# A change to a kernel

A Trainium2 kernel in Tile for eight cores. Each change is traced through the code before it is run; then its result is given, and at the end why.

## The inputs

From the reference program:

~~~python
D_MODEL = 2048
BATCH = 1
SEQ = 512
DEPTH = 1
GRID_W = 64
CTX_LEN = 256
MLA_HEADS = 8
MLA_NOPE = 128
MLA_ROPE = 64
MLA_QK_DIM = MLA_NOPE + MLA_ROPE
MLA_V = 128
MLA_Q_RANK = 512
MLA_KV_RANK = 256
NA_HEADS = 8
NA_HEAD_DIM = 128
NA_KH = 8
NA_KW = 16
MLA_OUT = MLA_HEADS * MLA_V
NA_WIDTH = NA_HEADS * NA_HEAD_DIM
MIX_WIDTH = MLA_OUT + NA_WIDTH
IN_MLA = MLA_Q_RANK + MLA_KV_RANK + MLA_ROPE
IN_WIDTH = IN_MLA + 3 * NA_WIDTH
N_EXPERTS = 16
EC_CAPACITY_FACTOR = 2
D_EXPERT = 1024
ROPE_THETA = 10000.0
EPS = 1e-6
Q_BLOCK = 128
N_MOD = 6
MLA_SCALE = MLA_QK_DIM ** -0.5
NA_SCALE = NA_HEAD_DIM ** -0.5
kernel_name = "hybrid_mla_natten_ec_moe_dit"
_drawn_inputs = setup_float32
def setup_float32(seed: int = 0) -> dict:
    key = jax.random.key(0)
    ks = jax.random.split(key, 32)
    f32 = jnp.float32
    D = D_MODEL
    def nrm(k, shape, scale):
        return jax.random.normal(k, shape, f32) * scale
    def gain(k, shape):
        return 1.0 + 0.02 * jax.random.normal(k, shape, f32)
    return {
        "x": nrm(ks[0], (BATCH, SEQ, D), 1.0),
        "c": nrm(ks[1], (BATCH, D), 1.0),
        "ctx": nrm(ks[2], (BATCH, CTX_LEN, D), 1.0),
        "c_ctx": nrm(ks[3], (D,), 1.0),
        "w_mod": nrm(ks[4], (DEPTH, D, N_MOD * D), 0.5 * D ** -0.5),
        "b_mod": nrm(ks[5], (DEPTH, N_MOD * D), 0.01),
        "g_norm1": gain(ks[6], (DEPTH, D)),
        "w_in": nrm(ks[7], (DEPTH, D, IN_WIDTH), D ** -0.5),
        "g_qa": gain(ks[8], (DEPTH, MLA_Q_RANK)),
        "w_qb": nrm(ks[9], (DEPTH, MLA_Q_RANK, MLA_HEADS * MLA_QK_DIM), MLA_Q_RANK ** -0.5),
        "g_kva": gain(ks[10], (DEPTH, MLA_KV_RANK)),
        "w_kvb": nrm(ks[11], (DEPTH, MLA_KV_RANK, MLA_HEADS * (MLA_NOPE + MLA_V)), MLA_KV_RANK ** -0.5),
        "g_q_mla": gain(ks[12], (DEPTH, MLA_QK_DIM)),
        "g_k_mla": gain(ks[13], (DEPTH, MLA_QK_DIM)),
        "g_q_na": gain(ks[14], (DEPTH, NA_HEAD_DIM)),
        "g_k_na": gain(ks[15], (DEPTH, NA_HEAD_DIM)),
        "rpb_na": nrm(ks[16], (DEPTH, NA_HEADS, 2 * NA_KH - 1, 2 * NA_KW - 1), 0.1),
        "g_out_mla": gain(ks[17], (DEPTH, MLA_OUT)),
        "g_out_na": gain(ks[18], (DEPTH, NA_WIDTH)),
        "w_out": nrm(ks[19], (DEPTH, MIX_WIDTH, D), MIX_WIDTH ** -0.5),
        "g_norm2": gain(ks[20], (DEPTH, D)),
        "w_router": nrm(ks[21], (DEPTH, D, N_EXPERTS), D ** -0.5),
        "w_gate": nrm(ks[22], (DEPTH, N_EXPERTS, D, D_EXPERT), D ** -0.5),
        "w_up": nrm(ks[23], (DEPTH, N_EXPERTS, D, D_EXPERT), D ** -0.5),
        "w_down": nrm(ks[24], (DEPTH, N_EXPERTS, D_EXPERT, D), D_EXPERT ** -0.5),
    }
def setup_float32(seed=0):
    import zlib
    import numpy as np
    out = dict(_drawn_inputs(seed))
    spreads = {}
    factors = {'b_mod': 3.359,
     'g_norm1': 8.0,
     'g_qa': 8.0,
     'g_kva': 8.0,
     'g_q_mla': 8.0,
     'g_k_mla': 8.0,
     'g_q_na': 8.0,
     'g_k_na': 8.0,
     'rpb_na': 8.0,
     'g_out_mla': 8.0,
     'g_out_na': 8.0,
     'g_norm2': 8.0}
    for name, (base, spread) in spreads.items():
        noise = np.random.default_rng([zlib.crc32(name.encode()), seed]).standard_normal(out[name].shape)
        drawn = base * np.exp(spread * noise) if base else spread * noise
        out[name] = __import__('jax').numpy.asarray(drawn.astype(out[name].dtype))
    for name, factor in factors.items():
        out[name] = (out[name] * factor).astype(out[name].dtype)
    return out
def setup_inputs():
    return {k: jnp.asarray(v).astype(jnp.bfloat16) for k, v in setup_float32(0).items()}
~~~

## The kernel

This version passes the check below. Parts that the changes do not touch are left out, as marked.

~~~python
import numpy as np
import ml_dtypes
import concourse.bass as bass
from concourse import mybir
from concourse.replica_groups import get_cc_xor_peer_info
BF = mybir.dt.bfloat16
H = mybir.dt.float16
F32 = mybir.dt.float32
A = mybir.AluOpType
AF = mybir.ActivationFunctionType
AX = mybir.AxisListType.X
EPS = 1e-6
ALL = ("core_a", "core_b", "hbm")
GRP = [list(range(8))]
def input_shard_spec():
    return {
        "w_qb": (None, None, ALL),
        "w_kvb": (None, None, ALL),
        "rpb_na": (None, ALL, None, None),
        "g_out_mla": (None, ALL),
        "g_out_na": (None, ALL),
        "w_out": (None, None, ALL),
# ... lines 23 to 37 left out
    def ab(fn, sign):
        a = np.where(isrow, fn(ar) * sign, 0.0)
        b = np.where(isrow, 0.0, fn(ac) * sign)
        return np.concatenate([a, b], axis=1)
# ... lines 42 to 48 left out
    rq, cq = p // 16, p % 16
# ... lines 50 to 61 left out
    selm = np.zeros((8, 128, 2, 16), np.float32)
# ... lines 63 to 68 left out
class _Mem:
    SIZE = {BF: 2, H: 2, F32: 4}
    def __init__(self, pool, total):
        self.pool, self.holes, self.used = pool, [(0, total)], {}
    def alloc(self, shape, dt, name, top=False):
# ... lines 74 to 84 left out
        t = self.pool.tile(shape, dt, name=name, offset=off)
        self.used[t.tensor.name] = (off, off + n)
        return t
    def fits(self, n, spare=0):
        return any(b - a >= n for a, b in self.holes) and sum(b - a for a, b in self.holes) >= n + spare
    def free(self, *tiles):
        for t in tiles:
            self.holes.append(self.used.pop(t.tensor.name))
        self.holes.sort()
        out = []
        for a, b in self.holes:
            if out and out[-1][1] == a:
                out[-1] = (out[-1][0], b)
            else:
                out.append((a, b))
        self.holes = out
def kernel(tc, ins, outs):
    nc = tc.nc
    out = outs[0]
    rope_d, mask_d, selm_d = [nc.inline_tensor(a, name=n) for a, n in zip(_tables(), ("ropec", "maskc", "selmc"))]
    pid = nc.sync.partition_id()
    x, ctx, w_in, w_mod = ins["x"], ins["ctx"], ins["w_in"], ins["w_mod"]
    sync_dep = mybir.DependencyInfo(mybir.DependencyClass.Sync, mybir.DependencyReason.DATA)
    with tc.sbuf_pool(name="all", bufs=1, reuse_waits="tile") as G, tc.tile_pool(name="dram", bufs=1, space=bass.MemoryType.DRAM) as DR, tc.psum_pool(name="ps", bufs=1) as PS:
        mem = _Mem(G, 206 * 1024)
        gt, free = mem.alloc, mem.free
        def b1(dt=F32, n=512):
            return PS.tile([128, n], dt, name="b1", tag="b1", bufs=2)
        def bl(dt=F32, n=512):
            return PS.tile([128, n], dt, name="bl", tag="bl", bufs=2)
        def b2(n=1024):
            return PS.tile([128, n], F32, name="b2", tag="b2", bufs=2)
        def after(ins_, dep):
            tc.add_manual_dep(ins_.ins, dep.ins.name, sync_dep, reason="order of the loads")
            return ins_
        line = []
        def queue(d):
            if len(line) >= 4:
                after(d, line[-4])
            line.append(d)
            return d
# ... lines 126 to 144 left out
        ropec = gt([128, 216], F32, "ropec_s")
# ... lines 146 to 156 left out
        def load_mod(ch, t, k0, k1):
            return nc.sync.dma_start(out=t[:, k0:k1, :], in_=w_mod[0, 128 * k0:128 * k1, bass.ds(pid * 256 + 2048 * ch, 256)].rearrange("(k p) c -> p k c", p=128))
# ... lines 159 to 162 left out
        def load_wi(i, k0=0, k1=16):
            off = (0, 832, 832 + 1024, 832 + 2048)[i]
            return nc.sync.dma_start(out=wi[:, k0:k1, 128 * i:128 * i + 128], in_=w_in[0, 128 * k0:128 * k1, bass.ds(pid * 128 + off, 128)].rearrange("(k p) c -> p k c", p=128))
# ... lines 166 to 179 left out
        padd = DR.tile([15, 64], BF, name="padd")
# ... lines 181 to 184 left out
        idh = gt([128, 128], H, "idh")
# ... lines 186 to 188 left out
        ones_b = gt([128, 128], BF, "ones_b")
# ... lines 190 to 208 left out
        eps_c, eps2_c, ls192, ls128, zero_c = (cst[:, i:i + 1] for i in range(5))
# ... lines 210 to 214 left out
        free(tid, tdx, tcol)
        def rsq(o, i, scale, eps, lbias, tmp):
            nc.scalar.activation(tmp, i, AF.Ln, bias=eps, scale=scale)
            nc.scalar.activation(o, tmp, AF.Exp, bias=lbias, scale=-0.5)
# ... lines 219 to 221 left out
        selm = gt([128, 2, 16], F32, "selm")
        x_own = gt([128, 4, 256], BF, "x_own")
        wr = gt([128, 2, 16], BF, "wr")
        gate1 = gt([128, 256], F32, "gate1")
        sh2 = gt([128, 256], F32, "sh2")
        a2 = gt([128, 256], F32, "a2")
        gate2 = gt([128, 256], F32, "gate2")
        qa_c, kva_c = colB[:, 16:20], colB[:, 20:22]
        gqn, gkn, gqr, gkr, gqna, gkna, gom, gon = (colB[:, i:i + 1] for i in range(22, 30))
        experts = []
        pend = [("w_gate", j, c) if i == 0 else ("w_up", j, c) for j in range(2) for c in range(4) for i in range(2)]
        pend += [("w_down", j, c) for c in range(4) for j in range(2)]
        pend = [(*e, h_) for e in pend for h_ in range(4)]
        loaded = {}
        def prefetch(n, spare=0):
            print("PF", len(pend), sum(b - a for a, b in mem.holes))
            for _ in range(n):
                if not pend or not mem.fits(2048, spare):
                    return
                nm, j, c, h_ = pend.pop(0)
                if nm == "w_down":
                    t = gt([128, 2, 512], BF, f"e_{nm}{j}{c}{h_}", top=True)
                    src = ins[nm][0, j, 256 * h_:256 * h_ + 256, 512 * c:512 * c + 512]
                else:
                    t = gt([128, 4, 256], BF, f"e_{nm}{j}{c}{h_}", top=True)
                    src = ins[nm][0, j, 512 * h_:512 * h_ + 512, 256 * c:256 * c + 256]
                queue(nc.sync.dma_start(out=t[:], in_=src.rearrange("(k p) f -> p k f", p=128)))
                loaded.setdefault((nm, j, c), []).append(t)
        with tc.collective(replica_groups=GRP, shared_outs=[t[:] for t in shared], sems=len(shared)) as cc:
            sems = {t.tensor.name: s for t, s in zip(shared, cc.sems)}
            def bcast(dst, src, **kw):
                s = sems[dst.tensor.name]
                cc.remote_dma_broadcast_einops(dst[:], src, remote_sem=s, **kw)
                trig = cc.last_trigger
                cc.wait_inc(s, 16, acquire=[dst[:]])
                return trig
            sc = gt([128, 32], H, "sc")
            pt = b1(BF, 128)
            nc.tensor.transpose(pt[:, 0:32], prmA[0:32, :], idb[0:32, 0:32])
            sil = nc.scalar.activation(sc[:], pt[:, 0:32], AF.Silu)
            pre = nc.scalar.preload_act_table_set("natural_log_exp_and_others")
            after(pre, sil)
            scr = gt([96, 2048], BF, "scr")
            rst = gt([128, 4], F32, "rst")
            sqx = nc.scalar.activation(scr[:], xt[:], AF.Square, accum_out=rst[0:96, 0:1])
            after(sqx, pre)
            rsq(rst[0:96, 2:3], rst[0:96, 0:1], 1.0 / 2048, eps_c[0:96], zero_c[0:96], rst[0:96, 1:2])
            dg = gt([96, 96], H, "dg")
            nc.vector.tensor_scalar(dg[:], idh[0:96, 0:96], rst[0:96, 2:3], None, A.mult)
            pm = [b2(), b2()]
            mods = []
            for k0 in (0, 8):
                for ch in range(2):
                    for t in range(2):
                        mods.append(None)
                        for k in range(k0, k0 + 8):
                            mm = nc.tensor.matmul(pm[ch][:, 512 * t:512 * t + 2], wm[ch][:, k, 128 * t:128 * t + 128], sc[:, k::16], start=k == 0, stop=k == 15)
                        mods[-1] = mm
            pt = b1(BF, 128)
            nc.tensor.transpose(pt[:], prmA[:], idb[:])
            nc.vector.tensor_copy(colA[:], pt[:])
            modp = gt([128, 8], F32, "modp")
            for ch in range(2):
                nc.vector.tensor_tensor(out=modp[:, 4 * ch:4 * ch + 4].rearrange("p (t l) -> p t l", l=2), in0=pm[ch][:].rearrange("p (t l) -> p t l", t=2)[:, :, 0:2], in1=colA[:, 32 + 2 * ch:34 + 2 * ch].unsqueeze(2).to_broadcast([128, 2, 2]), op=A.add)
            t_mod = bcast(every_mod, modp[:], repeat="R p f -> S p R f")
            after(load_wi(2, 0, 8), mods[-1])
            free(*wm)
            a1 = gt([128, 16, 2], F32, "a1")
            sh1 = gt([128, 16, 2], F32, "sh1")
            ev = every_mod[:].rearrange("p r (c t l) -> p r c t l", c=2, t=2)
            for l in range(2):
                nc.vector.tensor_copy(sh1[:, :, l].rearrange("p (r t) -> p r t", t=2), ev[:, :, 0, :, l])
                nc.vector.scalar_tensor_tensor(out=a1[:, :, l].rearrange("p (r t) -> p r t", t=2), in0=ev[:, :, 1, :, l], scalar=1.0, in1=colA[:, 36:52].rearrange("p (r t) -> p r t", t=2), op0=A.add, op1=A.mult)
            hx = gt([128, 16, 96], H, "hx")
            hf = gt([128, 16, 96], F32, "hf")
            t_h = []
            for q in range(4):
                tl = b1(F32, 384)
                for k in range(4):
                    kk = 4 * q + k
                    nc.tensor.matmul(tl[:, 96 * k:96 * k + 96], xt[:, 128 * kk:128 * kk + 128], dg[:], start=True, stop=True)
                tv = tl[:].rearrange("p (k t) -> p k t", k=4)
                ks = slice(4 * q, 4 * q + 4)
                for l, (u, v) in enumerate(((0, 64), (64, 96))):
                    nc.vector.tensor_tensor(out=hf[:, ks, u:v], in0=tv[:, :, u:v], in1=a1[:, ks, l:l + 1].to_broadcast([128, 4, v - u]), op=A.mult)
                    nc.vector.tensor_tensor(out=hx[:, ks, u:v], in0=hf[:, ks, u:v], in1=sh1[:, ks, l:l + 1].to_broadcast([128, 4, v - u]), op=A.add)
                t_h.append(bcast(every_h[q], hx[:, ks, :], repeat="R p k f -> S p R k f"))
            free(xt, scr, hf, dg, hx, prmA, idi, ddt)
            after(load_wi(2, 8, 16), t_h[2])
            pt = b1(BF, 128)
            nc.tensor.transpose(pt[:], prmB[:], idb[:])
            nc.vector.tensor_copy(colB[:], pt[:])
            nc.vector.tensor_copy(colB[64:96, 24:26], colB[32:64, 24:26])
            nc.vector.tensor_copy(colB[96:128, 24:26], colB[0:32, 24:26])
            free(prmB)
            def hl(k):
                return every_h[k // 4][:, :, k % 4, 0:64].rearrange("p r (b c) -> p b r c", c=16)
            def hc(k):
                return every_h[k // 4][:, :, k % 4, 64:96]
            bias3 = gt([128, 8, 48], BF, "bias3")
            pa = padd[:]
            for r in range(8):
                src = bass.AP(tensor=pa.tensor, offset=pa.offset + r * 64, ap=[[1, 16], [64, 8], [1, 48]])
                nc.sync.dma_start(out=bias3[16 * r:16 * r + 16, :, :], in_=src)
            pp, pk, pq = b2(768), b2(768), bl()
            def proj(dst, w0, k, with_ctx):
                mm = nc.tensor.matmul(dst[:, 0:512].rearrange("p (b r c) -> p b r c", b=4, r=8), wi[:, k, w0:w0 + 128], hl(k), start=k == 0, stop=k == 15)
                if with_ctx:
                    mm2 = nc.tensor.matmul(dst[:, 512:768].rearrange("p (r c) -> p r c", r=8), wi[:, k, w0:w0 + 128], hc(k), start=k == 0, stop=k == 15)
                    return mm, mm2
            for q in range(4):
                for k in range(4 * q, 4 * q + 4):
                    lastp = proj(pp, 0, k, True)[1]
                if q == 0:
                    for k in range(3):
                        for mm_ in proj(pk, 256, k, True):
                            after(mm_, lastp)
            p_own = gt([128, 768], H, "p_own")
            p_cp = nc.vector.tensor_copy(p_own[:, 0:512], pp[:, 0:512])
            nc.scalar.copy(p_own[:, 512:768], pp[:, 512:768])
            t_p = bcast(every_p, p_own[:], repeat="R p f -> S p R f")
            with tc.issue_after(p_cp.ins):
                wq = gt([128, 4, 256], H, "wq")
                wkv = gt([128, 2, 256], H, "wkv")
                for k in range(4):
                    g = qa_c[:, k:k + 1]
                    nc.vector.tensor_scalar(wq[:, k, 0:192], wq_s[:, k, :], g, None, A.mult)
                    nc.vector.tensor_scalar(wq[:, k, 192:224], wq_s[:, k, 160:192], g, None, A.mult)
                    nc.vector.tensor_scalar(wq[:, k, 224:256], wq_s[:, k, 128:160], g, None, A.mult)
                for k in range(2):
                    nc.vector.tensor_scalar(wkv[:, k, :], wkv_s[:, k, :], kva_c[:, k:k + 1], None, A.mult)
                tq = gt([128, 512], F32, "tq")
                tk1 = gt([128, 512], F32, "tk1")
                tk2 = gt([128, 512], F32, "tk2")
                for i, (t, gcol) in enumerate(((tq, gqr), (tk1, gkr), (tk2, gkr))):
                    o = 72 * i
                    t4 = t[:].rearrange("p (b r c) -> p b r c", b=4, r=8)
                    for b in range(4):
                        nc.vector.tensor_tensor(out=t4[:, b], in0=ropec[:, o:o + 8].unsqueeze(2).to_broadcast([128, 8, 16]), in1=ropec[:, o + 8 + 16 * b:o + 24 + 16 * b].unsqueeze(1).to_broadcast([128, 8, 16]), op=A.add)
                    nc.vector.tensor_scalar(t[:], t[:], gcol, None, A.mult)
                gqk = gt([128, 1], F32, "gqk")
                nc.vector.tensor_tensor(out=gqk[:], in0=gqn, in1=gkn, op=A.mult)
                nab = gt([128, 1280], BF, "nab")
                col = 0
                for b in range(4):
                    d0, d1 = (0 if b else 1), (3 if b < 3 else 2)
                    n = (d1 - d0) * 128
                    nc.vector.tensor_tensor(out=nab[:, col:col + n].rearrange("p (d r c) -> p d r c", r=8, c=16), in0=maskt[:, col:col + n].rearrange("p (d r c) -> p d r c", r=8, c=16), in1=bias3[:].rearrange("p r (d c) -> p d r c", c=16)[:, d0:d1], op=A.add)
                    col += n
                free(wq_s, wkv_s, maskt, bias3, padt)
            def later_mod(chs):
                for ch in chs:
                    wm.append(gt([128, 16, 256], BF, f"wm{ch}"))
                    for k in (0, 8):
                        queue(after(load_mod(ch, wm[ch], k, k + 8), t_p))
            for ch in range(2, 6):
                nc.sync.dma_start(out=rows[:, ch - 2, :], in_=bm[0:1, bass.ds(pid * 256 + 2048 * ch, 256)])
            nc.sync.dma_start(out=rows[:, 4, :], in_=ins["g_norm2"][:, :])
            queue(after(load_wi(1), p_cp))
            queue(after(load_wi(3), p_cp))
            later_mod((2, 3))
            wo = gt([128, 16, 256], BF, "wo")
            wos = ins["w_out"][0].rearrange("(k p) c -> p k c", p=128)
            for k in (8, 0):
                queue(after(nc.sync.dma_start(out=wo[:, k:k + 8, :], in_=wos[:, k:k + 8, :]), t_p))
            nc.sync.dma_start(out=selm[:], in_=selm_d[bass.ds(pid * 128, 128), :].rearrange("p (j e) -> p j e", j=2))
            nc.sync.dma_start(out=wr[:], in_=ins["w_router"][0].rearrange("(m p) e -> p m e", p=128))
            for r in range(8):
                nc.sync.dma_start(out=x_own[16 * r:16 * r + 16, :, :], in_=x[0, 64 * r:64 * r + 64, bass.ds(pid * 256, 256)].rearrange("(b c) d -> c b d", b=4))
            later_mod((4, 5))
            for k in range(3, 16):
                for mm_ in proj(pk, 256, k, True):
                    if k == 3:
                        after(mm_, lastp)
            kn_f = gt([128, 768], F32, "kn_f")
            sq = gt([128, 2, 768], BF, "sq")
            halves = ((0, 512), (512, 768))
            lnt = gt([128, 768], F32, "lnt")
            evp = every_p
            kpe = evp[0:64, 6, :]
            skv = gt([128, 2, 768], BF, "skv")
            sqp = gt([128, 4, 512], BF, "sqp")
            spe = gt([64, 768], BF, "spe")
            lnq = gt([128, 512], F32, "lnq")
            nc.vector.tensor_tensor(out=skv[:], in0=evp[:, 4:6, :], in1=evp[:, 4:6, :], op=A.mult)
            sqp_i = nc.vector.tensor_tensor(out=sqp[:], in0=evp[:, 0:4, 0:512], in1=evp[:, 0:4, 0:512], op=A.mult)
            after(nc.vector.tensor_copy(kn_f[:], pk[:]), sqp_i)
            nc.scalar.activation(sq[:, 1, :], kn_f[:], AF.Square)
            nc.scalar.activation(spe[:], kpe, AF.Square)
            kk = gt([128, 768], H, "kk")
            nc.gpsimd.tensor_tensor(out=kk[0:64, 0:512], in0=kpe[:, 0:512], in1=tk1[0:64, :], op=A.mult)
            nc.gpsimd.tensor_tensor(out=kk[64:96, 0:512], in0=evp[32:64, 6, 0:512], in1=tk2[32:64, :], op=A.mult)
            nc.gpsimd.tensor_tensor(out=kk[96:128, 0:512], in0=evp[0:32, 6, 0:512], in1=tk2[0:32, :], op=A.mult)
            nc.gpsimd.tensor_scalar(kk[0:64, 512:768], kpe[:, 512:768], gkr[0:64], None, A.mult)
            nc.gpsimd.memset(kk[64:128, 512:768], 0.0)
            zq = b2(1024)
            for i in range(2):
                for k in range(4):
                    nc.tensor.matmul(zq[:, 512 * i:512 * i + 512], wq[:, k, 128 * i:128 * i + 128], evp[:, k, 0:512], start=k == 0, stop=k == 3)
            pmk = [b1(), b1(F32, 256)]
            for h_, (u, v) in zip(pmk, halves):
                for k in range(2):
                    nc.tensor.matmul(h_[:], ones_b[:], skv[:, k, u:v], start=k == 0, stop=k == 1)
            zk = b2(768)
            for (u, v) in halves:
                for k in range(2):
                    nc.tensor.matmul(zk[:, u:v], wkv[:, k, 0:128], evp[:, 4 + k, u:v], start=k == 0, stop=k == 1)
            rkv = gt([128, 768], F32, "rkv")
            for h_, (u, v) in zip(pmk, halves):
                nc.scalar.activation(lnt[:, u:v], h_[:], AF.Ln, bias=eps_c, scale=1.0 / 256)
            nc.scalar.activation(rkv[:], lnt[:], AF.Exp, scale=-0.5)
            szq = gt([128, 2, 512], BF, "szq")
            nc.scalar.activation(szq[:, 0, :], zq[:, 0:512], AF.Square)
            nc.scalar.activation(szq[0:64, 1, :], zq[0:64, 512:1024], AF.Square)
            zku = gt([128, 768], F32, "zku")
            nc.vector.tensor_tensor(out=zku[:], in0=zk[:], in1=rkv[:], op=A.mult)
            sz = gt([128, 768], BF, "sz")
            nc.scalar.activation(sz[:], zku[:], AF.Square)
            ps1 = b2(768)
            for (u, v) in halves:
                nc.tensor.matmul(ps1[:, u:v], ones_b[0:64, :], spe[:, u:v], start=True, stop=False)
                nc.tensor.matmul(ps1[:, u:v], ones_b[:], sz[:, u:v], start=False, stop=True)
            qz = gt([128, 2, 512], F32, "qz")
            nc.vector.tensor_tensor(out=qz[:, 1, :], in0=zq[:, 512:1024], in1=tq[:], op=A.mult)
            nc.vector.tensor_scalar(qz[:, 0, :], zq[:, 0:512], gqk[:], None, A.mult)
            sq_ps = bl()
            nc.tensor.matmul(sq_ps[:], ones_b[:], szq[:, 0, :], start=True, stop=False)
            nc.tensor.matmul(sq_ps[:], ones_b[0:64, :], szq[0:64, 1, :], start=False, stop=True)
            scq = bl()
            for k in range(4):
                nc.tensor.matmul(scq[:], ones_b[:], sqp[:, k, :], start=k == 0, stop=k == 3)
            free(sqp, szq, wq, rkv)
            scq_s = gt([128, 512], F32, "scq_s")
            nc.scalar.activation(scq_s[:], scq[:], AF.Copy, scale=EPS * 192.0 / 512.0)
            nc.vector.tensor_tensor(out=scq_s[:], in0=scq_s[:], in1=sq_ps[:], op=A.add)
            rqm = gt([128, 512], F32, "rqm")
            rsq(rqm[:], scq_s[:], 1.0 / 192, eps2_c, ls192, lnq[:])
            rk_m = gt([128, 768], F32, "rk_m")
            rsq(rk_m[:], ps1[:], 1.0 / 192, eps_c, zero_c, lnt[:])
            qm = gt([128, 2, 512], H, "qm")
            km = gt([128, 2, 768], H, "km")
            kr = b2(768)
            for (u, v) in halves:
                nc.tensor.matmul(kr[:, u:v], ddh[:], kk[:, u:v], start=True, stop=True)
            nc.gpsimd.tensor_tensor(out=qm[:, 1, :], in0=qz[:, 1, :], in1=rqm[:], op=A.mult)
            nc.vector.tensor_tensor(out=qm[:, 0, :], in0=qz[:, 0, :], in1=rqm[:], op=A.mult)
            nc.vector.tensor_tensor(out=km[:, 0, :], in0=zku[:], in1=rk_m[:], op=A.mult)
            nc.vector.tensor_tensor(out=km[:, 1, :], in0=kr[:], in1=rk_m[:], op=A.mult)
            rvp = b1(F32, 8)
            for t in range(6):
                for k in range(2):
                    nc.tensor.matmul(rvp[:, t:t + 1], skv[:, k, 128 * t:128 * t + 128], ones_b[:, 0:1], start=k == 0, stop=k == 1)
            rv = gt([128, 2, 8], F32, "rv")
            rsq(rv[:, 1, 0:6], rvp[:, 0:6], 1.0 / 256, eps_c, zero_c, rv[:, 0, 0:6])
            pvm = b2(768)
            for t in range(6):
                for k in range(2):
                    nc.tensor.matmul(pvm[:, 128 * t:128 * t + 128], evp[:, 4 + k, 128 * t:128 * t + 128], wkv[:, k, 128:256], start=k == 0, stop=k == 1)
            vm = gt([128, 6, 128], H, "vm")
            nc.vector.tensor_tensor(out=vm[:], in0=pvm[:].rearrange("p (t d) -> p t d", t=6), in1=rv[:, 1, 0:6].unsqueeze(2).to_broadcast([128, 6, 128]), op=A.mult)
            for k in range(16):
                proj(pq, 128, k, False)
            vn = gt([128, 6, 128], H, "vn")
            qn_f = gt([128, 512], F32, "qn_f")
            nc.scalar.copy(qn_f[:], pq[:])
            nc.scalar.activation(sq[:, 0, 0:512], qn_f[:], AF.Square)
            qnT = gt([128, 512], H, "qnT")
            knT = gt([128, 768], H, "knT")
            rq = gt([128, 512], F32, "rq")
            rk = gt([128, 768], F32, "rk")
            ssq = b1()
            nc.tensor.matmul(ssq[:], ones_b[:], sq[:, 0, 0:512], start=True, stop=True)
            ssk = b2(768)
            for (u, v) in halves:
                nc.tensor.matmul(ssk[:, u:v], ones_b[:], sq[:, 1, u:v], start=True, stop=True)
            rsq(rq[:], ssq[:], 1.0 / 128, eps_c, ls128, lnt[:, 0:512])
            rsq(rk[:], ssk[:], 1.0 / 128, eps_c, zero_c, lnt[:])
            nc.vector.scalar_tensor_tensor(out=qnT[:], in0=qn_f[:], scalar=gqna, in1=rq[:], op0=A.mult, op1=A.mult)
            nc.vector.scalar_tensor_tensor(out=knT[:], in0=kn_f[:], scalar=gkna, in1=rk[:], op0=A.mult, op1=A.mult)
            scb = gt([128, 16, 32], H, "scb")
            nc.gpsimd.tensor_copy(scb[:], sc[:, 0:16].unsqueeze(2).to_broadcast([128, 16, 32]))
            def mod_late(pb, dsts):
                part = [pb[32 * i:32 * i + 32, 0:256] for i in range(4)]
                for i in range(4):
                    nc.tensor.matmul(part[i], ones_b[0:1, 0:32], rows[:, i, :], start=True, stop=False, skip_group_check=True, tile_position=(0, 32 * i))
                for k in range(16):
                    for i in range(4):
                        nc.tensor.matmul(part[i], scb[:, k, :], wm[2 + i][:, k, :], start=False, stop=k == 15, skip_group_check=True, tile_position=(0, 32 * i))
                for i, dst in enumerate(dsts):
                    if i == 2:
                        for o in range(2):
                            nc.vector.scalar_tensor_tensor(out=dst[32 * o:32 * o + 32, :], in0=part[i], scalar=1.0, in1=g2b[32 * i:32 * i + 32, :], op0=A.add, op1=A.mult)
                    else:
                        nc.vector.tensor_copy(dst[0:32, :], part[i])
                        nc.scalar.copy(dst[32:64, :], part[i])
                    nc.gpsimd.tensor_copy(dst[64:128, :], dst[0:64, :])
            g2b = gt([128, 256], F32, "g2b")
            pg = b1(F32, 256)
            nc.tensor.matmul(pg[:], ones_b[0:1, :], rows[:, 4, :], start=True, stop=True)
            nc.vector.tensor_copy(g2b[:], pg[:])
            free(every_p, skv, spe, sz, zku, rk_m, kk, tk1, tk2, tq, wkv, scq_s, rqm, qz, lnq, rv)
# ... lines 523 to 528 left out
            def soft(i, S, P, n):
                nm, sm, ri = st[:, i, 0:1], st[:, i, 1:2], st[:, i, 2:3]
                nc.vector.tensor_reduce(out=nm, in_=S, axis=AX, op=A.max, negate=True)
                nc.scalar.activation(P[:, 0:n], S, AF.Exp, bias=nm, accum_out=sm)
                nc.vector.reciprocal(out=ri, in_=sm)
                nc.vector.tensor_scalar(P[:, 0:n], P[:, 0:n], ri, None, A.mult)
            def finish(oT, gcol, dstt, every):
                nc.scalar.activation(sob[:], oT[:], AF.Square)
                nc.vector.tensor_scalar(dstt[:, 0:256].bitcast(H), oT[:], gcol, None, A.mult)
                sp = b1(F32, 4)
                for b in range(4):
                    nc.tensor.matmul(sp[:, b:b + 1], sob[:, 128 * b:128 * b + 128], ones_b[:, 0:1], start=True, stop=True)
                nc.vector.tensor_copy(dstt[:, 256:260], sp[:])
                return bcast(every, dstt[:], repeat="R p f -> S p R f")
            def attend(i, S, l0, vals, oT, b):
                n = 768 - l0
                w = turn[0] % 3
                turn[0] += 1
                P, pts = Pb[w], Pt[w]
                soft(i, S[:, l0:768], P, n)
                nb = n // 128
                tp = b1(H, 1024)
                for j in range(nb):
                    nc.tensor.transpose(tp[:, 128 * j:128 * j + 128], P[:, 128 * j:128 * j + 128], idh[:])
                (nc.vector.tensor_copy if i % 2 else nc.scalar.copy)(pts[:, 0:n], tp[:, 0:n])
                for j in range(nb):
                    nc.tensor.matmul(oT[:, 128 * b:128 * b + 128], vals[j], pts[:, 128 * j:128 * j + 128], start=j == 0, stop=j == nb - 1)
            on_s = gt([128, 260], F32, "on_s")
            om_s = gt([128, 260], F32, "om_s")
            col = 0
            sh2h = gt([128, 256], H, "sh2h")
            s2T = gt([128, 2, 128], H, "s2T")
            vnT = gt([128, 768], H, "vnT")
            def vproj(u, v, f, pv, k0, k1):
                for k in range(k0, k1):
                    o = pv[:, 0:v - u].rearrange("p (b r c) -> p b r c", b=4, r=8) if u == 0 else pv[:, 0:v - u].rearrange("p (r c) -> p r c", r=8)
                    nc.tensor.matmul(o, wi[:, k, 384:512], f(k), start=k == 0, stop=k == 15)
                if k1 == 16:
                    nc.scalar.copy(vnT[:, u:v], pv[:, 0:v - u])
            def mscore(b):
                S = b2(768)
                for (u, v) in halves:
                    for i in range(2):
                        nc.tensor.matmul(S[:, u:v], qm[:, i, 128 * b:128 * b + 128], km[:, i, u:v], start=i == 0, stop=i == 1)
                return S
            vmt = [vm[:, j, :] for j in range(6)]
            Ss = [mscore(0), mscore(1)]
            pb_ = bl()
            pv = bl()
            omT = bl()
            vproj(0, 512, hl, pv, 0, 8)
            mod_late(pb_, (gate1, sh2, a2, gate2))
            for k in range(16):
                nc.gpsimd.tensor_tensor(out=wo[:, k, :].bitcast(H), in0=wo[:, k, :], in1=gate1[:], op=A.mult)
            free(*wm[2:], g2b, scb)
            prefetch(120, 22000)
            attend(4, Ss[0], 0, vmt, omT, 0)
            Ss.append(mscore(2))
            vproj(0, 512, hl, pv, 8, 16)
            attend(5, Ss[1], 0, vmt, omT, 1)
            Ss.append(mscore(3))
            pv1 = bl()
            vproj(512, 768, hc, pv1, 0, 16)
            attend(6, Ss[2], 0, vmt, omT, 2)
            nc.vector.tensor_copy(sh2h[:], sh2[:])
            tp2 = b1(H, 1024)
            for m in range(2):
                nc.tensor.transpose(tp2[:, 128 * m:128 * m + 128], sh2h[:, 128 * m:128 * m + 128], idh[:])
            nc.vector.tensor_copy(s2T[:].rearrange("p m t -> p (m t)"), tp2[:, 0:256])
            tpv = b1(H, 1024)
            for t in range(6):
                nc.tensor.transpose(tpv[:, 128 * t:128 * t + 128], vnT[:, 128 * t:128 * t + 128], idh[:])
            nc.vector.tensor_copy(vn[:].rearrange("p t d -> p (t d)"), tpv[:, 0:768])
            attend(7, Ss[3], 0, vmt, omT, 3)
            t_om = finish(omT, gom, om_s, every_om)
            free(vnT, wi, *every_h)
            prefetch(120, 24000)
            onT = bl()
            wr2 = gt([128, 2, 16], H, "wr2")
            a2c = gt([128, 2], F32, "a2c")
            pa2 = b1(F32, 256)
            for m in range(2):
                nc.tensor.matmul(pa2[:, 128 * m:128 * m + 128], a2[:, 128 * m:128 * m + 128], idf[:], start=True, stop=True)
                nc.vector.tensor_copy(a2c[:, m:m + 1], pa2[:, 128 * m:128 * m + 1])
                nc.vector.tensor_scalar(wr2[:, m, :], wr[:, m, :], a2c[:, m:m + 1], None, A.mult)
            for b in range(4):
                k0, k1 = max(b - 1, 0), min(b + 2, 4)
                n = (k1 - k0) * 128
                S = b2(768)
                l0 = 512 - n
                nc.tensor.matmul(S[:, l0:512], qnT[:, 128 * b:128 * b + 128], knT[:, 128 * k0:128 * k1], start=True, stop=False)
                nc.tensor.matmul(S[:, l0:512], flipb[:], nab[:, col:col + n], start=False, stop=True)
                nc.tensor.matmul(S[:, 512:768], qnT[:, 128 * b:128 * b + 128], knT[:, 512:768], start=True, stop=True)
                col += n
                attend(b, S, l0, [vn[:, kk_, :] for kk_ in list(range(k0, k1)) + [4, 5]], onT, b)
            t_on = finish(onT, gon, on_s, every_on)
            free(qnT, knT, vn, vm, qm, km, qn_f, kn_f, sq, rq, rk, lnt, nab, st, sob, *Pb, *Pt)
            prefetch(120, 34000)
            x1 = gt([128, 4, 256], H, "x1")
# ... lines 628 to 637 left out
            def inv(i, e):
                nc.vector.reduce_sum(out=rs[:, i, :], in_=e[:, :, 256:260].rearrange("p r b -> p b r"), axis=AX)
                rsq(rab[:, i, :], rs[:, i, :], 1.0 / 1024, eps_c, zero_c, rsl[:, i, :])
            def merge(i, e):
                res = []
                for b in range(4):
                    if b % 2 == 0:
                        p_ = (b1, bl)[i]()
                    o = p_[:, 256 * (b % 2):256 * (b % 2) + 256]
                    for k in range(8):
                        nc.tensor.matmul(o, e[:, k, 64 * b:64 * b + 64].bitcast(H), wo[:, 8 * i + k, :].bitcast(H), start=k == 0, stop=k == 7)
                    res.append(o)
                return res
            inv(0, every_om)
            for b, pa in enumerate(merge(0, every_om)):
                nc.vector.scalar_tensor_tensor(out=tmp[:, b, :], in0=pa, scalar=rab[:, 0, b:b + 1], in1=x_own[:, b, :], op0=A.mult, op1=A.add)
            inv(1, every_on)
            for b, pa in enumerate(merge(1, every_on)):
                nc.vector.scalar_tensor_tensor(out=x1[:, b, :], in0=pa, scalar=rab[:, 1, b:b + 1], in1=tmp[:, b, :], op0=A.mult, op1=A.add)
                nc.scalar.activation(x1q[:, b, :], x1[:, b, :], AF.Square, accum_out=lg[:, 64 + b:65 + b])
                tpz = b2()[:, 0:512].bitcast(H)
                for m in range(2):
                    nc.tensor.transpose(tpz[:, 128 * m:128 * m + 128], x1[:, b, 128 * m:128 * m + 128], idh[:])
                nc.scalar.copy(zT[:, :, 128 * b:128 * b + 128], tpz[:, 0:256].rearrange("p (m t) -> p m t", m=2))
            pl = b1(F32, 128)
            for b in range(4):
                for m in range(2):
                    nc.tensor.matmul(pl[:, 16 * b:16 * b + 16], zT[:, m, 128 * b:128 * b + 128], wr2[:, m, :], start=m == 0, stop=m == 1)
            for m in range(2):
                nc.tensor.matmul(pl[:, 64:80], s2T[:, m, :], wr[:, m, :], start=m == 0, stop=m == 1)
            nc.vector.tensor_copy(lg[:, 0:64], pl[:, 0:64])
            nc.vector.tensor_copy(lg[:, 68:84], pl[:, 64:80])
            for b in range(4):
                nc.gpsimd.tensor_tensor(out=z[:, b, :], in0=x1[:, b, :], in1=a2[:], op=A.mult)
            t_l = bcast(every_l, lg[:], repeat="R p f -> S p R f")
            free(wo, every_on, every_om, on_s, om_s, tmp, zT, s2T, sh2h, x1q)
# ... lines 674 to 689 left out
            nc.vector.reduce_sum(out=tot[:], in_=every_l[:].rearrange("p r f -> p f r"), axis=AX)
            rsq(r2[:], tot[:, 64:68], 1.0 / 2048, eps_c, zero_c, rs[:, 2, :])
            for b in range(4):
                nc.vector.scalar_tensor_tensor(out=lo[:, b, :], in0=tot[:, 16 * b:16 * b + 16], scalar=r2[:, b:b + 1], in1=tot[:, 68:84], op0=A.mult, op1=A.add)
            nc.vector.tensor_reduce(out=mx[:, 0, :], in_=lo[:], axis=AX, op=A.max)
            nc.vector.tensor_tensor(out=lo[:], in0=lo[:], in1=mx[:, 0, :].unsqueeze(2).to_broadcast([128, 4, 16]), op=A.subtract)
            nc.scalar.activation(lo[:], lo[:], AF.Exp)
            nc.vector.reduce_sum(out=mx[:, 1, :], in_=lo[:], axis=AX)
            nc.vector.reciprocal(out=mx[:, 2, :], in_=mx[:, 1, :])
            nc.vector.tensor_tensor(out=aff[:], in0=lo[:], in1=mx[:, 2, :].unsqueeze(2).to_broadcast([128, 4, 16]), op=A.mult)
            for j in range(2):
                nc.vector.tensor_tensor(out=ownt[:, j], in0=aff[:], in1=selm[:, j, :].unsqueeze(1).to_broadcast([128, 4, 16]), op=A.mult)
            nc.vector.reduce_sum(out=own[:], in_=ownt[:], axis=AX)
            for j in range(2):
                bc = b1()
                for b in range(4):
                    nc.tensor.matmul(bc[:, 128 * b:128 * b + 128], own[:, j, b:b + 1].to_broadcast([128, 128]), idf[:], start=True, stop=True)
                for b in range(4):
                    nc.vector.scalar_tensor_tensor(out=junk[:], in0=bc[:], scalar=own[:, j, b:b + 1], in1=thr[:, b, :], op0=A.subtract, op1=A.is_gt, accum_out=rnk[:, b, j:j + 1])
# ... lines 709 to 793 left out
~~~

## The check

Each version is built for the chip and then run in the instruction-level simulator with its race detector on. The run must end, and the outputs must be finite and agree with the reference within bounds. A version can fail by a data race, a semaphore race, a deadlock, NaN or inf, wrong values, a read of memory that it has not written, or a refusal by the build. The simulator fills memory that was never written with NaN and refuses most reads of bytes that still belong to an earlier tile. Tile gives a tile its slot at its first write; tiles of one tag take their slots in the order in which the code first writes them, while other ready work may be reordered; a deadlock over slots is found when the kernel is built. The race detector takes semaphore waits and drains, with what follows from them, as order. Queue order serves between TensorE's matmuls and transposes, except in the row-tile case below; on another engine it does not order a compute instruction's write after an earlier compute instruction's read, whatever the distance. It also counts as data races, when nothing orders them, two engines on one PSUM bank and 32-partition quadrant, reads included; two matmuls from different row tiles of one tiling mode into one bank and quadrant; and two Pool instructions in which different Q7 cores both read or both write the same 16 partitions, the cores being counted from each operand's start partition. A wait on an engine's compute instruction covers its earlier compute instructions. Most reads of SBUF or PSUM bytes last written under another tensor's name are refused, padding included.

## Change 1, to the kernel above

~~~diff
--- before.py
+++ after.py
@@ -332,10 +332,6 @@
             for q in range(4):
                 for k in range(4 * q, 4 * q + 4):
                     lastp = proj(pp, 0, k, True)[1]
-                if q == 0:
-                    for k in range(3):
-                        for mm_ in proj(pk, 256, k, True):
-                            after(mm_, lastp)
             p_own = gt([128, 768], H, "p_own")
             p_cp = nc.vector.tensor_copy(p_own[:, 0:512], pp[:, 0:512])
             nc.scalar.copy(p_own[:, 512:768], pp[:, 512:768])
@@ -357,8 +353,8 @@
                     o = 72 * i
                     t4 = t[:].rearrange("p (b r c) -> p b r c", b=4, r=8)
                     for b in range(4):
-                        nc.vector.tensor_tensor(out=t4[:, b], in0=ropec[:, o:o + 8].unsqueeze(2).to_broadcast([128, 8, 16]), in1=ropec[:, o + 8 + 16 * b:o + 24 + 16 * b].unsqueeze(1).to_broadcast([128, 8, 16]), op=A.add)
-                    nc.vector.tensor_scalar(t[:], t[:], gcol, None, A.mult)
+                        (nc.gpsimd if i else nc.vector).tensor_tensor(out=t4[:, b], in0=ropec[:, o:o + 8].unsqueeze(2).to_broadcast([128, 8, 16]), in1=ropec[:, o + 8 + 16 * b:o + 24 + 16 * b].unsqueeze(1).to_broadcast([128, 8, 16]), op=A.add)
+                    (nc.gpsimd if i else nc.vector).tensor_scalar(t[:], t[:], gcol, None, A.mult)
                 gqk = gt([128, 1], F32, "gqk")
                 nc.vector.tensor_tensor(out=gqk[:], in0=gqn, in1=gkn, op=A.mult)
                 nab = gt([128, 1280], BF, "nab")
@@ -385,16 +381,18 @@
             for k in (8, 0):
                 queue(after(nc.sync.dma_start(out=wo[:, k:k + 8, :], in_=wos[:, k:k + 8, :]), t_p))
             nc.sync.dma_start(out=selm[:], in_=selm_d[bass.ds(pid * 128, 128), :].rearrange("p (j e) -> p j e", j=2))
-            nc.sync.dma_start(out=wr[:], in_=ins["w_router"][0].rearrange("(m p) e -> p m e", p=128))
+            nc.gpsimd.dma_start(out=wr[:], in_=ins["w_router"][0].rearrange("(m p) e -> p m e", p=128))
             for r in range(8):
-                nc.sync.dma_start(out=x_own[16 * r:16 * r + 16, :, :], in_=x[0, 64 * r:64 * r + 64, bass.ds(pid * 256, 256)].rearrange("(b c) d -> c b d", b=4))
+                nc.gpsimd.dma_start(out=x_own[16 * r:16 * r + 16, :, :], in_=x[0, 64 * r:64 * r + 64, bass.ds(pid * 256, 256)].rearrange("(b c) d -> c b d", b=4))
             later_mod((4, 5))
-            for k in range(3, 16):
+            for k in range(16):
                 for mm_ in proj(pk, 256, k, True):
-                    if k == 3:
+                    if k == 0:
                         after(mm_, lastp)
             kn_f = gt([128, 768], F32, "kn_f")
             sq = gt([128, 2, 768], BF, "sq")
+            nc.scalar.copy(kn_f[:], pk[:])
+            nc.scalar.activation(sq[:, 1, :], kn_f[:], AF.Square)
             halves = ((0, 512), (512, 768))
             lnt = gt([128, 768], F32, "lnt")
             evp = every_p
@@ -404,9 +402,7 @@
             spe = gt([64, 768], BF, "spe")
             lnq = gt([128, 512], F32, "lnq")
             nc.vector.tensor_tensor(out=skv[:], in0=evp[:, 4:6, :], in1=evp[:, 4:6, :], op=A.mult)
-            sqp_i = nc.vector.tensor_tensor(out=sqp[:], in0=evp[:, 0:4, 0:512], in1=evp[:, 0:4, 0:512], op=A.mult)
-            after(nc.vector.tensor_copy(kn_f[:], pk[:]), sqp_i)
-            nc.scalar.activation(sq[:, 1, :], kn_f[:], AF.Square)
+            nc.vector.tensor_tensor(out=sqp[:], in0=evp[:, 0:4, 0:512], in1=evp[:, 0:4, 0:512], op=A.mult)
             nc.scalar.activation(spe[:], kpe, AF.Square)
             kk = gt([128, 768], H, "kk")
             nc.gpsimd.tensor_tensor(out=kk[0:64, 0:512], in0=kpe[:, 0:512], in1=tk1[0:64, :], op=A.mult)
@@ -489,15 +485,7 @@
             knT = gt([128, 768], H, "knT")
             rq = gt([128, 512], F32, "rq")
             rk = gt([128, 768], F32, "rk")
-            ssq = b1()
-            nc.tensor.matmul(ssq[:], ones_b[:], sq[:, 0, 0:512], start=True, stop=True)
-            ssk = b2(768)
-            for (u, v) in halves:
-                nc.tensor.matmul(ssk[:, u:v], ones_b[:], sq[:, 1, u:v], start=True, stop=True)
-            rsq(rq[:], ssq[:], 1.0 / 128, eps_c, ls128, lnt[:, 0:512])
-            rsq(rk[:], ssk[:], 1.0 / 128, eps_c, zero_c, lnt[:])
-            nc.vector.scalar_tensor_tensor(out=qnT[:], in0=qn_f[:], scalar=gqna, in1=rq[:], op0=A.mult, op1=A.mult)
-            nc.vector.scalar_tensor_tensor(out=knT[:], in0=kn_f[:], scalar=gkna, in1=rk[:], op0=A.mult, op1=A.mult)
+            lnt2 = rk
             scb = gt([128, 16, 32], H, "scb")
             nc.gpsimd.tensor_copy(scb[:], sc[:, 0:16].unsqueeze(2).to_broadcast([128, 16, 32]))
             def mod_late(pb, dsts):
@@ -566,40 +554,47 @@
                 if k1 == 16:
                     nc.scalar.copy(vnT[:, u:v], pv[:, 0:v - u])
             def mscore(b):
-                S = b2(768)
+                S = b2(1024)
                 for (u, v) in halves:
                     for i in range(2):
                         nc.tensor.matmul(S[:, u:v], qm[:, i, 128 * b:128 * b + 128], km[:, i, u:v], start=i == 0, stop=i == 1)
                 return S
             vmt = [vm[:, j, :] for j in range(6)]
             Ss = [mscore(0), mscore(1)]
-            pb_ = bl()
+            ssq, ssk = b1(), b1()
+            nc.tensor.matmul(ssq[:], ones_b[:], sq[:, 0, 0:512], start=True, stop=True)
+            nc.tensor.matmul(ssk[:], ones_b[:], sq[:, 1, 0:512], start=True, stop=True)
+            nc.tensor.matmul(Ss[0][:, 768:1024], ones_b[:], sq[:, 1, 512:768], start=True, stop=True)
+            nc.scalar.activation(lnt2[:, 0:512], ssk[:], AF.Ln, bias=eps_c, scale=1.0 / 128)
+            nc.scalar.activation(lnt2[:, 512:768], Ss[0][:, 768:1024], AF.Ln, bias=eps_c, scale=1.0 / 128)
+            nc.scalar.activation(rk[:], lnt2[:], AF.Exp, bias=zero_c, scale=-0.5)
+            rsq(rq[:], ssq[:], 1.0 / 128, eps_c, ls128, lnt[:, 0:512])
+            nc.vector.scalar_tensor_tensor(out=qnT[:], in0=qn_f[:], scalar=gqna, in1=rq[:], op0=A.mult, op1=A.mult)
+            nc.vector.scalar_tensor_tensor(out=knT[:], in0=kn_f[:], scalar=gkna, in1=rk[:], op0=A.mult, op1=A.mult)
             pv = bl()
             omT = bl()
-            vproj(0, 512, hl, pv, 0, 8)
-            mod_late(pb_, (gate1, sh2, a2, gate2))
+            vproj(0, 512, hl, pv, 0, 16)
+            attend(4, Ss[0], 0, vmt, omT, 0)
+            Ss.append(mscore(2))
+            vproj(512, 768, hc, Ss[1][:, 768:1024], 0, 16)
+            attend(5, Ss[1], 0, vmt, omT, 1)
+            mod_late(Ss[2][:, 768:1024], (gate1, sh2, a2, gate2))
             for k in range(16):
                 nc.gpsimd.tensor_tensor(out=wo[:, k, :].bitcast(H), in0=wo[:, k, :], in1=gate1[:], op=A.mult)
             free(*wm[2:], g2b, scb)
             prefetch(120, 22000)
-            attend(4, Ss[0], 0, vmt, omT, 0)
-            Ss.append(mscore(2))
-            vproj(0, 512, hl, pv, 8, 16)
-            attend(5, Ss[1], 0, vmt, omT, 1)
             Ss.append(mscore(3))
-            pv1 = bl()
-            vproj(512, 768, hc, pv1, 0, 16)
+            tpv = b1(H, 1024)
+            for t in range(6):
+                nc.tensor.transpose(tpv[:, 128 * t:128 * t + 128], vnT[:, 128 * t:128 * t + 128], idh[:])
+            nc.vector.tensor_copy(vn[:].rearrange("p t d -> p (t d)"), tpv[:, 0:768])
             attend(6, Ss[2], 0, vmt, omT, 2)
+            attend(7, Ss[3], 0, vmt, omT, 3)
             nc.vector.tensor_copy(sh2h[:], sh2[:])
             tp2 = b1(H, 1024)
             for m in range(2):
                 nc.tensor.transpose(tp2[:, 128 * m:128 * m + 128], sh2h[:, 128 * m:128 * m + 128], idh[:])
             nc.vector.tensor_copy(s2T[:].rearrange("p m t -> p (m t)"), tp2[:, 0:256])
-            tpv = b1(H, 1024)
-            for t in range(6):
-                nc.tensor.transpose(tpv[:, 128 * t:128 * t + 128], vnT[:, 128 * t:128 * t + 128], idh[:])
-            nc.vector.tensor_copy(vn[:].rearrange("p t d -> p (t d)"), tpv[:, 0:768])
-            attend(7, Ss[3], 0, vmt, omT, 3)
             t_om = finish(omT, gom, om_s, every_om)
             free(vnT, wi, *every_h)
             prefetch(120, 24000)
~~~

### Trace

1. The hunks, in order.
 - Hunk 1 drops the three early `pk` trips from the `pp` loop.
 - Hunk 2 moves the building of `tk1` and `tk2` from VectorE to Pool (`nc.gpsimd if i`).
 - Hunk 3 loads `wr` and `x_own` through `nc.gpsimd.dma_start`. It runs `proj(pk, ...)` for k = 0 to 15 in one loop, copies `pk` to `kn_f` on ScalarE and squares it at once.
 - Hunk 4 removes the VectorE copy and its manual edge to `sqp_i`.
 - Hunk 5 removes the early `ssq`/`ssk` block and sets `lnt2 = rk`.
 - Hunk 6 makes scores `b2(1024)`. `ssq` and columns 0:512 of `ssk` go into `b1`, and the rest of `ssk` into `Ss[0][:, 768:1024]`. The ctx `vproj` goes into `Ss[1][:, 768:1024]` and `mod_late` into `Ss[2][:, 768:1024]`. `mod_late`, `prefetch` and `tpv` change places.

2. `pk` accumulation. First trip: k=0 gives `start=k == 0`, on columns 0:512 (bank 0) and 512:768 (bank 1). Middle trip k=8 has neither flag, and k=15 has `stop`. Each bank holds one open group. Does the removed block leave a product out? `range(3, 16)` became `range(16)`, so all 16 are present, and the weights `wi[:, k, 256:384]` come from the two halves of `load_wi(2)`. Each product appears once.

3. Slots of tag b2 (2 buffers). First writes run pm0, pm1, pp, pk, zq, zk, ps1, kr, pvm, S0, S1, S2, S3. `zk` needs the slot of `pk`, whose only reader is now `nc.scalar.copy(kn_f[:], pk[:])`. That copy depends on no tile of a later slot, and dropping the edge to `sqp_i` only removes a constraint. The tag's size was already 1024 through `zq=b2(1024)`, so `b2(1024)` adds no PSUM.

4. `tk1`/`tk2` on Pool. Both inputs and the output are SBUF, so the Trainium skill's PSUM page, which bars GpSimd from PSUM, is respected. Shapes are [128, 8, 16] with broadcasts inside the partition, and the scalar `gkr` is [128, 1]. `colB` and `ropec` are written earlier. The `issue_after` edge concerns only the VectorE queue.

5. Could Pool cores race? The adds write `tk2` from partition 0, so core 2 writes 32 to 47. Then partitions 32 to 47 of `in1=tk2[32:64, :]` are read by core 0, counting from the operand's start. The GPSIMD page of the Trainium skill says consecutive Pool instructions are no barrier between cores and asks for a semaphore wait. Tile tracks this RAW pair and owns all semaphores. The printed code already contains such a pair: `nc.gpsimd.tensor_copy(dst[64:128, :], dst[0:64, :])`, then the `wo` product reading all of `gate1`. The wait on the last `tk2` instruction also covers the earlier Pool writes to partitions 64 to 127 before `kk[64:96]` and `kk[96:128]` are written. The first `kk` instruction writes 0:64 from partition 0, the same core map as `tk1`. No unordered cross-core pair comes from the move.

6. Pool DMAs. `wr` moves [128, 2, 16] bf16 with no cast. `x_own` moves, for r = 0, 3 and 7, partitions 0:16, 48:64 and 112:128 with 512-byte runs, also without cast or transpose, so SWDGE is legal. Each destination is one fresh tile, and its readers (`wr2`, the `pl` matmuls, the `tmp` line) are ordered by Tile. One operand needs a closer look: `bass.ds(pid * 256, 256)` with `pid = nc.sync.partition_id()`. The value is made through the sync engine and is now used in an instruction issued by gpsimd. Every printed `pid` use before was on `nc.sync`. Values are cached per engine, so the builder either makes the value on Pool or refuses it. The printed lines do not decide which, and the Trainium skill does not say. It stays an open build risk.

7. `kn_f` and `sq`. Both are allocated before the moved ScalarE copy and Square, and `kn_f` is still read by the `knT` line. The order of `gt` calls is unchanged, so offsets up to `prefetch` are the same. `wm[2:]`, `g2b` and `scb` are still freed before the second `prefetch`, with no SBUF allocation or free between its old and new place.

8. `rk` as scratch. `lnt2[:, 0:512]` comes from `ssk` and `lnt2[:, 512:768]` from `Ss[0]`, so all 768 columns are written before `activation(rk[:], lnt2[:], AF.Exp, ...)` runs in place, each element at its own address. Tile orders this RAW on the same bytes. `rq` uses `lnt[:, 0:512]` as before. Scale 1/128 and the biases match the old calls.

9. Shared bank in `Ss[0]`. The scores fill 0:512 in bank 0 and 512:768 in bank 1, with i=1 giving `stop`. The matmul into 768:1024 has `start=True`; does it destroy scores? The PSUM page says a first matmul clears bits over the bank, not data, and the group at 512:768 is complete. Could the scheduler place it between i=0 and i=1? Tile gives same-bank TensorE pairs of one tensor queue order, so the trace order holds. The ScalarE Ln read and the VectorE max in `soft` touch one bank, and Tile serialises two engines on a bank within a tensor.

10. `Ss[1]`. Ctx `vproj` runs k=0 to 15 into 768:1024: k=0 starts, k=8 adds, k=15 stops, and no other start falls in that bank meanwhile. `pv[:, 0:256]` of a slice has 8 by 32 columns after rearrange. `vnT[:, 512:768]` is copied out before `attend(5, ...)`. `vproj(0, 512, hl, pv, 0, 16)` fills the other part with start at 0 and stop at 15.

11. `mod_late` in `Ss[2]`. It follows `Ss.append(mscore(2))`, so index 2 exists. `part[i]` is partitions 32i:32i+32 of columns 768:1024. Each start clears one quadrant of bank 1, and i=0..3 are different quadrants, so the four open groups are independent. Are row tiles mixed? All positions are `(0, 32 * i)`, row origin 0; the score matmuls ahead use the full array, another tiling mode. The scores at 512:768 keep their data, and `attend(6, ...)` reads them after the four evacuations by Tile's bank order.

12. Slots of b1 and bl. b1 runs rvp, pg, ssq, ssk, tp(4), tp(5), tpv, tp(6), tp(7), tp2, sp. Each needs the slot of an earlier one, whose readers are traced earlier: `ssq` is read by `rsq(rq...)` and `ssk` by its Ln, both before tp(4). `pv` takes the slot of `sq_ps` and `omT` that of `pq`, read by `qn_f`; `onT` waits for the `vnT` copy. S3 waits for S1, read by `attend(5)` and the copy, and S2 for S0. No cycle forms.

13. Reads before writes. `gate1`, `sh2` and `a2` are written by `mod_late` before the `wo` product, `sh2h` and the `a2c` block. `vn` is written from `tpv` before `onT`, with both parts of `vnT` complete. `qnT` and `knT` are written before the neighbourhood loop. `wi` and `every_h` are freed after the last `vproj`.

14. Weighing. The riskiest new memory access is `mod_late` in the live score bank of `Ss[2]`; it closes on `part = [pb[32 * i:32 * i + 32, 0:256] ...]` after a finished score group, with clears that spare data. The remaining risk is the sync-made `pid` in the Pool load of `x_own`, a possible refusal at build that no printed line establishes. The forecast is that the version passes, with that refusal as the likeliest alternative.

Verdict before the run: it passes the check (chance of passing: 62 in 100).

### Result

The version was refused by the build.

~~~text
AssertionError: Invalid engine Pool for AP AP(tensor=DRamTensorHandle(name='x', shape=VecI64([1, 512, 2048]), dtype=dt.bfloat16, base_partition=0, manual_sbuf_range=None, manual_base_name=None, donated_from=None), offset=RuntimeValue(val=BinaryOp(left=RuntimeValue(val=RegisterHandle(name="SP_tmp_partition_id_94", engine=SP), min_val=0, max_val=7, guaranteed_mod_val=0, out_of_modulus=1), right=RuntimeValue(val=256, min_val=256, max_val=256, guaranteed_mod_val=0, out_of_modulus=256), op=mult), min_val=0, max_val=1792, guaranteed_mod_val=0, out_of_modulus=256), ap=[[2048, 16], [32768, 4], [1, 256]], const_val=None, runtime_checks=(), dep_tracking_offset=None)
~~~

## Trying a fix

Step 6 found this fault: engine `Pool` is refused for the AP of `x` whose offset multiplies the SP register `SP_tmp_partition_id_94` by 256. The `x_own` load needs a Pool-made id; the `wr` load uses none, and every other printed `pid` load stays on sync.

~~~diff
--- before.py
+++ after.py
@@ -383,6 +383,7 @@
             nc.sync.dma_start(out=selm[:], in_=selm_d[bass.ds(pid * 128, 128), :].rearrange("p (j e) -> p j e", j=2))
             nc.gpsimd.dma_start(out=wr[:], in_=ins["w_router"][0].rearrange("(m p) e -> p m e", p=128))
+            pid_pool = nc.gpsimd.partition_id()
             for r in range(8):
-                nc.gpsimd.dma_start(out=x_own[16 * r:16 * r + 16, :, :], in_=x[0, 64 * r:64 * r + 64, bass.ds(pid * 256, 256)].rearrange("(b c) d -> c b d", b=4))
+                nc.gpsimd.dma_start(out=x_own[16 * r:16 * r + 16, :, :], in_=x[0, 64 * r:64 * r + 64, bass.ds(pid_pool * 256, 256)].rearrange("(b c) d -> c b d", b=4))
             later_mod((4, 5))
             for k in range(16):
~~~

The eight `x_own` loads then take their offset from a Pool register holding the same core number, so the same 256 columns are read and no SP value reaches Pool. No tile, offset or PSUM slot changes. The open risks are whether the builder offers the id on Pool inside the collective block and a race in the moved Pool or shared-bank work that the refusal hid. Traced orders favour a pass. Chance of passing: 70 in 100.

The patched version passed the check.

The pass confirms that an id made by `nc.gpsimd.partition_id()` is accepted in the Pool loads of `x_own`, and that the check finds no second fault behind the refusal; the patched version was not run on a chip. The patch cures the fault, adds no order between loads and gives up no part of the change. No other printed Pool instruction uses `pid`, so no other place needs mending. No hunk was tested alone.

## Why change 1 failed

A register-held offset in an access pattern must belong to the engine that issues the DMA. The rule is read from the build's message, and the pass with an id made on Pool bears it out. It fits the Trainium skill's overview page, which gives each engine its own sequencer and instruction stream. Before the change, `x_own` was loaded through `nc.sync`, the engine on which `pid` is made.

On a chip. The build refuses this version, so no program exists and nothing reaches a chip.

The trace in hindsight. Step 6 reached the deciding operand and left two outcomes open: "the builder either makes the value on Pool or refuses it". Its own observation, "Every printed `pid` use before was on `nc.sync`", together with `nc.sync.partition_id()` and values cached per engine, pointed to refusal. A value made on one engine is not remade on another for the kernel's author; the patched version had to ask for it through `nc.gpsimd.partition_id()`.

The same step called SWDGE legal from the partitions, the run length and the absence of a cast or transpose, before asking about the source offset. Step 14 named this refusal the likeliest alternative and still forecast a pass, although a refusal by the build comes before every race or value question.

Steps 3, 4 and 9 to 12 hold, the b1, b2 and bl slot orders included. The patched version keeps those moves and both kinds of Pool load, and it passed.

To carry over. When a DMA moves to another issuing engine, check each runtime offset in its access pattern for the engine whose register holds it, here `nc.sync.partition_id()` used from `nc.gpsimd`. An offset register of a different engine than the issuer is refused at build; make the value on the issuing engine.
